# A change to a kernel

A Trainium2 kernel in raw Bass. Each change is traced through the code before it is run; then its result is given, and at the end why.

## The inputs

From the reference program:

~~~python
D_MODEL = 2048
BATCH = 1
SEQ = 1024
DEPTH = 1
MIX_WIDTH = D_MODEL
LRU_WIDTH = MIX_WIDTH // 2
LRU_BLOCKS = 8
LRU_BLOCK_DIM = LRU_WIDTH // LRU_BLOCKS
CONV_WIDTH = 4
LRU_C = 8.0
ATT_WIDTH = MIX_WIDTH - LRU_WIDTH
ATT_HEADS = 8
HEAD_DIM = ATT_WIDTH // ATT_HEADS
KV_LATENT = 256
IDX_HEADS = 16
IDX_DIM = 64
INDEX_TOPK = 256
Q_BLOCK = 128
REL_BUCKETS = 32
REL_MAX_DIST = 128
EPS = 1e-6
IN_SIZES = (
    LRU_WIDTH,
    LRU_WIDTH,
    ATT_HEADS * HEAD_DIM,
    KV_LATENT,
    ATT_WIDTH,
    IDX_HEADS * IDX_DIM,
    IDX_DIM,
    IDX_HEADS,
)
IN_COLS = sum(IN_SIZES)
IN_SPLITS = tuple(int(v) for v in np.cumsum(IN_SIZES)[:-1])
kernel_name = "hymba_rglru_dsa_hybrid"
_drawn_inputs = setup_inputs
def setup_inputs(seed: int = 0) -> dict:
    key = jax.random.key(seed)
    ks = jax.random.split(key, 20)
    f32 = jnp.float32
    nrm = lambda k, shape, scale: jax.random.normal(k, shape, f32) * scale
    a0 = jax.random.uniform(ks[9], (DEPTH, LRU_WIDTH), f32, 0.9, 0.999)
    s0 = a0 ** (1.0 / LRU_C)
    lam = jnp.log(s0) - jnp.log1p(-s0)
    return {
        "x": nrm(ks[0], (BATCH, SEQ, D_MODEL), 1.0),
        "norm_g": 1.0 + nrm(ks[1], (DEPTH, D_MODEL), 0.02),
        "w_in": nrm(ks[2], (DEPTH, D_MODEL, IN_COLS), D_MODEL ** -0.5),
        "conv_w": nrm(ks[3], (DEPTH, CONV_WIDTH, LRU_WIDTH), CONV_WIDTH ** -0.5),
        "conv_b": nrm(ks[4], (DEPTH, LRU_WIDTH), 0.01),
        "lru_wa": nrm(ks[5], (DEPTH, LRU_BLOCKS, LRU_BLOCK_DIM, LRU_BLOCK_DIM), LRU_BLOCK_DIM ** -0.5),
        "lru_ba": nrm(ks[6], (DEPTH, LRU_WIDTH), 0.01),
        "lru_wx": nrm(ks[7], (DEPTH, LRU_BLOCKS, LRU_BLOCK_DIM, LRU_BLOCK_DIM), LRU_BLOCK_DIM ** -0.5),
        "lru_bx": nrm(ks[8], (DEPTH, LRU_WIDTH), 0.01),
        "lru_lambda": lam,
        "ckv_norm_g": 1.0 + nrm(ks[10], (DEPTH, KV_LATENT), 0.02),
        "idx_k_norm_g": 1.0 + nrm(ks[11], (DEPTH, IDX_DIM), 0.02),
        "idx_k_norm_b": nrm(ks[12], (DEPTH, IDX_DIM), 0.01),
        "w_uk": nrm(ks[13], (DEPTH, ATT_HEADS, HEAD_DIM, KV_LATENT), HEAD_DIM ** -0.5),
        "w_uv": nrm(ks[14], (DEPTH, ATT_HEADS, KV_LATENT, HEAD_DIM), KV_LATENT ** -0.5),
        "w_out": nrm(ks[15], (DEPTH, MIX_WIDTH, D_MODEL), MIX_WIDTH ** -0.5),
        "rel_bias": nrm(ks[16], (REL_BUCKETS, ATT_HEADS), 0.5),
        "final_norm_g": 1.0 + nrm(ks[17], (D_MODEL,), 0.02),
    }
def setup_inputs(seed=0):
    import zlib
    import numpy as np
    out = dict(_drawn_inputs(seed))
    spreads = {}
    factors = {'norm_g': 4.841,
     'conv_b': 10.77,
     'lru_ba': 64.0,
     'lru_bx': 64.0,
     'ckv_norm_g': 8.0,
     'idx_k_norm_g': 8.0,
     'idx_k_norm_b': 8.0,
     'final_norm_g': 8.002}
    for name, (base, spread) in spreads.items():
        noise = np.random.default_rng([zlib.crc32(name.encode()), seed]).standard_normal(out[name].shape)
        drawn = base * np.exp(spread * noise) if base else spread * noise
        out[name] = __import__('jax').numpy.asarray(drawn.astype(out[name].dtype))
    for name, factor in factors.items():
        out[name] = (out[name] * factor).astype(out[name].dtype)
    return out
~~~

## The kernel

This version passes the check below. Parts that the changes do not touch are left out, as marked.

~~~python
import math
from contextlib import ExitStack
import concourse.bass as bass
from concourse import mybir
F32 = mybir.dt.float32
F32R = mybir.dt.float32r
BF16 = mybir.dt.bfloat16
ALU = mybir.AluOpType
ACT = mybir.ActivationFunctionType
AX = mybir.AxisListType
ds = bass.ds
P = 128
D = 2048
S = 1024
KT = D // P
QB = S // P
LRU = 1024
G = LRU // P
CONV = 4
NH = 8
HD = 128
C = 256
CT = C // P
IH = 16
ID = 64
TOPK = 256
BUCKETS = 32
MAX_DIST = 128
EPS = 1e-6
NT = 512
COL_XA, COL_GA, COL_Q, COL_CKV, COL_GB, COL_QI, COL_KI = 0, 1024, 2048, 3072, 3328, 4352, 5376
KW = ID + IH
PIECES = 4
PK = KT // PIECES
T_KW, T_C, T_QI, T_LRU, T_ATT = 0, 1, 3, 11, 27
TILES = 43
PARS = (CONV + 4) * G + CT + 2
XB = 4
AHEAD = 3
FIRST_SCORED = TOPK // P
UNITS = 2 * (QB - FIRST_SCORED)
FULL = sum((q + 1) * P for q in range(QB))
OFF = [P * q * (q + 1) // 2 for q in range(QB)]
SCORED = FULL - OFF[FIRST_SCORED]
NEG = -3.0e38
TAKEN = -3.38e38
BIG = 1.0e30
ROUNDS = TOPK // 8
BR = 3 * P
OC = 512
OCH = D // OC
OPK = 2
OP = KT // OPK
HALF_T = 4
def off(q):
    return OFF[q] - OFF[FIRST_SCORED]
class Tally:
    def __init__(self, sem):
        self.sem, self.base, self.n = sem, 0, 0
    def did(self, ins):
        ins.then_inc(self.sem, 1)
        self.n += 1
        return self.base + self.n
    def now(self):
        return self.base + self.n
    def enter(self, i, per):
        self.start, self.per = self.base + self.n, per
        self.base, self.n = self.start + i * per, 0
    def leave(self, count):
        assert self.n == self.per, (self.n, self.per)
        self.base, self.n = self.start + count * self.per, 0
def layer(nc, a, out):
    x, w_in, w_out = a["x"][0], a["w_in"][0], a["w_out"][0]
    yl_d = nc.dram_tensor("y_lru_dram", [G, P, S], F32).ap()
    q_d = nc.dram_tensor("q_dram", [NH, P, S], F32).ap()
    gate_d = nc.dram_tensor("gate_dram", [NH, P, S], F32).ap()
    c_d = nc.dram_tensor("c_dram", [CT, P, S], F32).ap()
    wk_d = nc.dram_tensor("wuk_dram", [NH, P, CT, HD], F32).ap()
    bias_h = nc.dram_tensor("bias_rows", [NH, P * BR], F32)
    bias_d = bias_h.ap()
    ctx = ExitStack()
    with ctx:
        def sem(name):
            return ctx.enter_context(nc.semaphore(name))
        def alloc(stack):
            return lambda name, shape, dt=F32: stack.enter_context(nc.sbuf_tensor(name, shape, dt))
        sb = alloc(ctx)
        hT_hi = sb("hT_hi", [P, KT, S], F32R)
        hT_lo = sb("hT_lo", [P, KT, S], F32R)
        ident = sb("ident", [P, P])
# ... lines 91 to 107 left out
        w_hi = sbp("w_hi", [P, PIECES, PK, P], F32R)
        w_lo = sbp("w_lo", [P, PIECES, PK, P], F32R)
        p0 = ExitStack()
        s0 = alloc(p0)
        xin = s0("xin", [P, XB, D])
# ... lines 113 to 156 left out
        th = sC("th", [P, S])
# ... lines 158 to 179 left out
        before = 4 * (CT * S + 6 * S + 21 * P + 14 * 2 * P + 4 * P + 4 * CT * HD + 4 * P + 2 * P)
# ... lines 181 to 187 left out
        wo_raw = s4("wo_raw", [P, 4, OPK, OC])
        gf_bc = s4("gf_bc", [P, D])
        wo_lo = s4("wo_lo", [P, 2, OPK, OC], F32R)
        res01 = s4("res01", [P, 2, D])
        s4("wo_pad", [P, P])
        wo_hi = s4("wo_hi", [P, 2, OPK, OC], F32R)
# ... lines 194 to 199 left out
        PS = [ctx.enter_context(nc.psum_tensor(f"ps{i}", [P, S], F32)) for i in range(4)]
        PJ, X = PS[0:2], PS[2:4]
        PROB_AT = [15 * P, 16 * P, 18 * P, 8 * P, 0, 15 * P, 8 * P, 0]
        prob = [prob_sb[:, PROB_AT[q]:PROB_AT[q] + (q + 1) * P] for q in range(QB)]
        LG = [PS[0][:, 0:NT], PS[0][:, NT:S], PS[1][:, 0:NT], PS[1][:, NT:S], PS[2], PS[0], PS[1], PS[2]]
        LAST = [3, 4, 4, 5, 5, 4, 3, 3]
# ... lines 206 to 225 left out
        x_norm = sem("x_norm")
        x_tp = sem("x_tp")
        h_hi = sem("h_hi")
        h_lo = sem("h_lo")
        w_in_s = [sem(f"w_in{j}") for j in range(PIECES)]
        w_hi_s = sem("w_hi_s")
        w_lo_s = sem("w_lo_s")
# ... lines 233 to 290 left out
        wo_in = [sem(f"wo_in{i}") for i in range(4)]
        wo_hi_s = sem("wo_hi_s")
        wo_lo_s = sem("wo_lo_s")
        wo_used = sem("wo_used")
        gf_in = sem("gf_in")
        res_in = sem("res_in")
        o_mm = sem("o_mm")
        o_add = sem("o_add")
# ... lines 299 to 302 left out
        out_st = [sem(f"out_st{q}") for q in range(HALF_T)]
        act_step = sem("act_step")
        dve_step = sem("dve_step")
        pool_step = sem("pool_step")
        def cols(t0, step=0, i=0):
            return ds(t0 + step * i, P)
        def w_rows(c0, n):
            v = w_in.rearrange("(j k p) e -> j p k e", j=PIECES, p=P)
            return [v[j, :, :, ds(c0, n)] for j in range(PIECES)]
        block = ctx.enter_context(nc.Block())
        @block.sync
        def _(sp):
            def weights(t, c0, n=P):
                for j, src in enumerate(w_rows(c0, n)):
                    sp.wait_ge(w_lo_s, 4 * t + j + 1)
                    sp.dma_start(w_raw[:, j, :, 0:n], src).then_inc(w_in_s[j], 16)
            def x_load(i):
                sp.dma_start(xin[:, i, :], x[i * P:(i + 1) * P, :]).then_inc(x_in[i], 16)
            x_load(0)
            sp.dma_start(g_bc[:, :], a["norm_g"].broadcast_to([P, D])).then_inc(g_in, 16)
# ... lines 323 to 337 left out
            sp.wait_ge(bias_cp, 1)
            sp.wait_ge(x_norm, QB - 1)
            sp.dma_start(bias_d.rearrange("h (p m) -> h p m", p=P),
                         bias_sb[:, :].rearrange("h (o m) -> h o m", o=1).broadcast_to([NH, P, BR])).then_inc(bias_st, 16)
# ... lines 342 to 351 left out
            def lru_loads(g):
                weights(T_LRU + 2 * g, COL_XA + g * P)
                weights(T_LRU + 1 + 2 * g, COL_GA + g * P)
            def gate_loads(g):
                sp.wait_ge(gates_mm, g + 1)
                sp.dma_start(w_gates[:, 0, :], a["lru_wa"][0, ds(g, 1)].rearrange("o i j -> (o i) j")
                             ).then_inc(gw_in, 16)
                sp.dma_start(w_gates[:, 1, :], a["lru_wx"][0, ds(g, 1)].rearrange("o i j -> (o i) j")
                             ).then_inc(gw_in, 16)
# ... lines 361 to 368 left out
            def att_loads(h):
                weights(T_ATT + 2 * h, COL_Q + h * P)
                weights(T_ATT + 1 + 2 * h, COL_GB + h * P)
            def att_stores(h):
                sp.wait_ge(pj_free[1], h + T_ATT // 2 + 2)
                sp.dma_start(q_d[ds(h, 1)].rearrange("o p s -> (o p) s"), av[:, :]).then_inc(q_st, 16)
                sp.wait_ge(pj_free[0], h + (T_ATT + 1) // 2 + 2)
                sp.dma_start(gate_d[ds(h, 1)].rearrange("o p s -> (o p) s"), rg[:, :]).then_inc(gate_st, 16)
# ... lines 377 to 389 left out
            def kv_loads(h, p):
                sp.dma_start(wk[p][:, :, :], wk_d[ds(h, 1)].rearrange("o p t d -> (o p) t d")).then_inc(kv_ld[p], 16)
                sp.dma_start(wv[p][:, :, :], a["w_uv"][0, ds(h, 1)].rearrange("o (t p) d -> (o p) t d", p=P)
                             ).then_inc(kv_ld[p], 16)
            def qb_loads(h, p):
                sp.dma_start(qT[p][:, :], q_d[ds(h, 1)].rearrange("o p s -> (o p) s")).then_inc(qb_ld[p], 16)
                src = bias_d[ds(h, 1), P - 1:P - 1 + P * (BR - 1)].rearrange("o (p m) -> (o p) m", p=P)[:, 0:2 * P]
                sp.dma_start(tb[p][:, :], src).then_inc(qb_ld[p], 16)
            def tail_loads(h):
                for k in range(2):
                    sp.wait_ge(yl_lo, 2 * h + k + 1)
                    sp.dma_start(yl_raw[:, :], yl_d[ds(h, 1), :, k * NT:(k + 1) * NT].rearrange(
                        "o p s -> (o p) s")).then_inc(yl_ld, 16)
            def head_loads(h, p):
                sp.wait_ge(kv_mm_s, 4 * h - 4)
                kv_loads(h, p)
                sp.wait_ge(lg_used, 8 * h - 8)
                qb_loads(h, p)
                tail_loads(h - 1)
# ... lines 409 to 427 left out
            def out_weights(cg, chunk, js=range(OP)):
                for j in js:
                    sp.wait_ge(wo_lo_s, 8 * cg + j + 1)
                    sp.dma_start(wo_raw[:, j % 4, :, :], v_out[j, :, :, ds(chunk * OC, OC)]
                                 ).then_inc(wo_in[j % 4], 16)
            sp.wait_ge(kv_mm_s, 4 * NH)
            out_weights(0, 0, range(2))
# ... lines 435 to 439 left out
            sp.wait_ge(y_att, 4 * NH + 1)
            def token_rows(th, q):
                return slice((th * HALF_T + q) * P, (th * HALF_T + q + 1) * P)
            def residual(th, q):
                sp.dma_start(res[q], x[token_rows(th, q), :]).then_inc(res_in, 16)
            def stores(th):
                for q in range(HALF_T):
                    sp.wait_ge(f_out, HALF_T * th + q + 1)
                    sp.dma_start(out[0, token_rows(th, q), :], res[q]).then_inc(out_st[q], 16)
            for q in range(HALF_T):
                residual(0, q)
# ... lines 451 to 457 left out
            for q in range(HALF_T):
                sp.wait_ge(out_st[q], 16)
                residual(1, q)
                if q == 1:
                    out_weights(OCH + 1, 1, range(2))
            out_weights(OCH + 1, 1, range(2, OP))
            with sp.Fori(2, OCH) as c:
                out_weights(c + OCH, c)
            stores(1)
            for q in range(HALF_T):
                sp.wait_ge(out_st[q], 32)
        @block.gpsimd
        def _(pool):
            nc.gpsimd.sem_inc(w_lo_s, PIECES)
            nc.gpsimd.sem_inc(wo_lo_s, 4)
            step = Tally(pool_step)
            nc.gpsimd.memset(ident[:, :], 0.0).then_inc(pool_step, 1)
            nc.gpsimd.memset(causal[:, :], 0.0).then_inc(pool_step, 1)
            pool.wait_ge(pool_step, 2)
            nc.gpsimd.affine_select(out=ident[:, :], in_=ident[:, :], compare_op=ALU.not_equal, fill=1.0,
                                    base=0, pattern=[[-1, P]], channel_multiplier=1).then_inc(id_made, 1)
            nc.gpsimd.affine_select(out=causal[:, :], in_=causal[:, :], compare_op=ALU.is_ge, fill=NEG,
                                    base=0, pattern=[[-1, P]], channel_multiplier=1).then_inc(consts, 1)
            for i in range(QB - XB):
                pool.wait_ge(x_tp, 2 * i + 2)
                pool.dma_start(xin[:, i, :], x[(i + XB) * P:(i + XB + 1) * P, :]).then_inc(x_rest[i], 16)
            def low(t, n=P):
                for j in range(PIECES):
                    pool.wait_ge(w_hi_s, 4 * t + j + 1)
                    nc.gpsimd.tensor_tensor(w_lo[:, j, :, 0:n], w_raw[:, j, :, 0:n],
                                            w_hi[:, j, :, 0:n].bitcast(F32), ALU.subtract).then_inc(w_lo_s, 1)
            low(T_KW, KW)
            with pool.Fori(1, TILES) as t:
                low(t)
            pool.wait_ge(gate_st, 16 * (NH + 1))
            pool.wait_ge(wuk_st, 32)
            with pool.Fori(0, NH) as h:
                for r in range(4):
                    pool.wait_ge(o_used, 4 * h + r + 3)
                    pool.dma_start(gate[:, r % 2, :], gate_d[ds(h, 1), :, 2 * r * P:2 * (r + 1) * P].rearrange(
                        "o p s -> (o p) s")).then_inc(gate_ld[r % 2], 16)
            pool.wait_ge(p_tp, 8 * NH + 3)
            with pool.Fori(0, 2 * OCH) as c:
                for j in range(OP):
                    pool.wait_ge(wo_hi_s, 8 * c + j + 1)
                    nc.gpsimd.tensor_tensor(wo_lo[:, j % 2, :, :], wo_raw[:, j % 4, :, :],
                                            wo_hi[:, j % 2, :, :].bitcast(F32), ALU.subtract).then_inc(wo_lo_s, 1)
        @block.scalar
        def _(act):
            nc.scalar.sem_inc(ix_relu, 2)
            nc.scalar.sem_inc(pj_free[0], 1)
            nc.scalar.sem_inc(pj_free[1], 1)
            nc.scalar.sem_inc(p_cp, 4)
            nc.scalar.sem_inc(o_sq, 1)
# ... lines 512 to 517 left out
            def square(i):
                act.wait_ge(x_in[i] if i < XB else x_rest[i - XB], 16)
                step.did(nc.scalar.activation(junk[:, :], xin[:, i % XB, :], ACT.Square,
                                              accum_out=stat[:, i % XB:i % XB + 1]))
            def root_x(i):
                act.wait_ge(act_step, i + 2)
                nc.scalar.activation(stat[:, XB + i % XB:XB + i % XB + 1], stat[:, i % XB:i % XB + 1], ACT.Sqrt,
                                     scale=1.0 / D, bias=eps[:, :]).then_inc(x_sd, 1)
            def high_x(i):
                for j in range(2):
                    act.wait_ge(x_tp, 2 * i + j + 1)
                    nc.scalar.activation(
                        hT_hi[:, 8 * j:8 * j + 8, i * P:(i + 1) * P],
                        PS[2 * (i % 2) + j][:, :].rearrange("p (t s) -> p t s", s=P), ACT.Copy).then_inc(h_hi, 1)
            def high(t, js=range(PIECES), n=P):
                for j in js:
                    act.wait_ge(w_in_s[j], 16 * t + 16)
                    act.wait_ge(w_used, 4 * t + j + 1)
                    nc.scalar.activation(w_hi[:, j, :, 0:n], w_raw[:, j, :, 0:n], ACT.Copy).then_inc(w_hi_s, 1)
            act.wait_ge(eps_made, 1)
            s = step.did(nc.scalar.activation(junk[:, 0:1], eps[:, :], ACT.Sqrt))
# ... lines 539 to 542 left out
            act.wait_ge(bias_mm, 1)
            nc.scalar.activation(bias_sb[:, :], X[0][0:NH, 0:BR], ACT.Copy).then_inc(bias_cp, 1)
            for i in range(QB):
                if i + 1 < QB:
                    root_x(i + 1)
                if i + 2 < QB:
                    square(i + 2)
                if i == QB - 1:
                    high(0, n=KW)
                high_x(i)
            high(1)
            act.wait_ge(small_tp, 1)
            nc.scalar.activation(par_t[:, :], X[1][:, 0:PARS], ACT.Copy).then_inc(small_cp, 1)
            act.wait_ge(bias_st, 16)
            act.wait_ge(w_used, done(0))
            nc.scalar.activation(kw_sb[:, :], PJ[0][0:KW, :], ACT.Copy).then_inc(pj_free[0], 1)
            high(2)
            act.wait_ge(w_used, done(1))
            nc.scalar.activation(c_sb[:, 0, :], PJ[1][:, :], ACT.Copy).then_inc(pj_free[1], 1)
            act.wait_ge(pj_free[1], 2)
            nc.scalar.activation(c_sq[:, 0, :], c_sb[:, 0, :], ACT.Square).then_inc(c_sq_s, 1)
# ... lines 564 to 566 left out
            act.wait_ge(w_used, done(2))
            nc.scalar.activation(c_sb[:, 1, :], PJ[0][:, :], ACT.Copy).then_inc(pj_free[0], 1)
            act.wait_ge(pj_free[0], 3)
            nc.scalar.activation(c_sq[:, 1, :], c_sb[:, 1, :], ACT.Square).then_inc(c_sq_s, 1)
# ... lines 571 to 575 left out
            act.wait_ge(k_ln, 1)
            nc.scalar.activation(ki_hi[0:ID, :], k_t[:, :], ACT.Copy).then_inc(k_ln, 1)
            nc.scalar.activation(ki_hi[ID:P, :], k_t[:, :], ACT.Copy).then_inc(k_ln, 1)
            high(4)
            act.wait_ge(sp_in, 1)
# ... lines 581 to 584 left out
            act.wait_ge(w_tp, 1)
            def stacks(t, par):
                act.wait_ge(w_used, done(t))
                act.wait_ge(ix_mm, t * UNITS - UNITS * (T_QI - 1))
                nc.scalar.activation(stack_a[par][0:ID, :], PJ[par][0:ID, :], ACT.Copy).then_inc(st_hi, 1)
                nc.scalar.activation(stack_b[par][ID:P, :], PJ[par][ID:P, :], ACT.Copy).then_inc(st_hi, 1)
            def relus(t, ms):
                for m in ms:
                    q = FIRST_SCORED + m % (UNITS // 2)
                    w = (q + 1) * P
                    k = t * UNITS + (m - UNITS * T_QI)
                    act.wait_ge(ix_mm, k + 1 + 2 * UNITS)
                    act.wait_ge(ix_acc, k + 7)
                    nc.scalar.activation(relu[m % 2][:, 0:w], X[m % 2][:, 0:w], ACT.Relu).then_inc(ix_relu, 1)
            def act_b(t, par):
                stacks(t - 1, 1 - par)
                for j in range(PIECES):
                    high(t + 1, [j])
                    relus(t - 1, range(min(4 * j, UNITS), min(4 * j + 4, UNITS)))
# ... lines 604 to 638 left out
            def att(h, last):
                high(h * 2 + (T_ATT + 1))
                act.wait_ge(w_used, h * 8 + done(T_ATT))
                act.wait_ge(q_st, h * 16 + 16)
                nc.scalar.activation(av[:, :], PJ[1][:, :], ACT.Copy, scale=-HD ** -0.5).then_inc(pj_free[1], 1)
                if not last:
                    high(h * 2 + (T_ATT + 2))
                act.wait_ge(w_used, h * 8 + done(T_ATT + 1))
                act.wait_ge(pj_free[0], h + (T_ATT + 1) // 2 + 1)
                nc.scalar.activation(ig[:, :], PJ[0][:, :], ACT.Sigmoid).then_inc(d_sig, 1)
# ... lines 649 to 658 left out
            def kv(h, p, part):
                for k in range(2):
                    act.wait_ge(kv_mm_s, 4 * h + 2 * part + k + 1)
                    src = X[1][:, k * NT:(k + 1) * NT]
                    if part == 0:
                        dst = kT[p][:, k * NT:(k + 1) * NT]
                    else:
                        dst, src = vN[p][:, 4 * k:4 * k + 4, :], src.rearrange("p (t d) -> p t d", d=HD)
                    nc.scalar.activation(dst, src, ACT.Copy).then_inc(kv_cp, 1)
            def softexp(h, q):
                act.wait_ge(lg_used, 8 * h + q + 1)
                nc.scalar.activation(prob[q], prob[q], ACT.Exp, scale=-1.0,
                                     bias=sums[:, q, 0:1], accum_out=sums[:, q, 1:2]).then_inc(p_exp, 1)
            def p_copy(h, q):
                act.wait_ge(p_tp, 8 * h + q + 4)
                if q % 2 == 0:
                    act.wait_ge(ro_mm, 4 * h + q // 2 + 3)
                nc.scalar.activation(pT[(q // 2) % 2][:, 0:q + 1, (q % 2) * P:(q % 2) * P + P],
                                     LG[q][:, 0:(q + 1) * P].rearrange("p (t s) -> p t s", s=P),
                                     ACT.Copy).then_inc(p_cp, 1)
# ... lines 679 to 705 left out
            act_head(7, 1, last=True)
            def out_high(cg, js):
                for j in js:
                    act.wait_ge(wo_in[j % 4], 32 * cg + 16 * (j // 4) + 16)
                    act.wait_ge(wo_used, 8 * cg + j + 1)
                    nc.scalar.activation(wo_hi[:, j % 2, :, :], wo_raw[:, j % 4, :, :], ACT.Copy
                                         ).then_inc(wo_hi_s, 1)
            def squares(cg, c, half=None):
                for q in range(HALF_T):
                    act.wait_ge(o_add, 4 * cg + q + 9)
                    act.wait_ge(o_sq, 4 * cg + q + 1)
                    nc.scalar.activation(junk4[:, :], res[q][:, ds(c * OC, OC)], ACT.Square,
                                         accum_out=ssq[:, q, ds(c, 1)]).then_inc(o_sq, 1)
                    if half == 1 and q > 0:
                        root_mean(q - 1, 1)
                if half == 0:
                    root_mean(0, HALF_T)
                if half == 1:
                    root_mean(HALF_T - 1, 1)
            def root_mean(q, n):
                act.wait_ge(f_tot, 1 if n > 1 else q + 2)
                nc.scalar.activation(fstat[:, 1, q:q + n], fstat[:, 0, q:q + n], ACT.Sqrt, scale=1.0 / D,
                                     bias=eps[:, :]).then_inc(f_sd, 1)
            out_high(0, range(2))
            for half in range(2):
                with act.Fori(0, OCH - 1) as c:
                    out_high(c + OCH * half, range(2, OP))
                    out_high(c + (OCH * half + 1), range(2))
                    squares(c + OCH * half, c)
                out_high(OCH * half + OCH - 1, range(2, OP))
                if half == 0:
                    out_high(OCH, range(2))
                squares(OCH * half + OCH - 1, OCH - 1, half)
        @block.tensor
        def _(pe):
            nc.tensor.sem_inc(w_used, PIECES)
            nc.tensor.sem_inc(wo_used, 2)
            nc.tensor.sem_inc(ix_mm, 2 * UNITS)
            nc.tensor.sem_inc(gates_mm, 1)
            nc.tensor.sem_inc(p_tp, 3)
            nc.tensor.sem_inc(ro_mm, 4)
            pe.wait_ge(bias_in, 32)
            nc.tensor.matmul(X[0][0:NH, 0:BR], rel[:, :], onehot[:, :], start=True, stop=True).then_inc(bias_mm, 1)
            pe.wait_ge(id_made, 1)
            pe.wait_ge(bias_cp, 1)
            with pe.Fori(0, QB // XB) as k:
                for u in range(XB):
                    pe.wait_ge(x_norm, k * XB + u + 1)
                    for j in range(2):
                        pe.wait_ge(h_lo, k * (2 * XB) + 2 * u + j + 1)
                        for n in range(8):
                            last = nc.tensor.transpose(PS[2 * (u % 2) + j][:, n * P:(n + 1) * P],
                                                       xin[:, u, (8 * j + n) * P:(8 * j + n + 1) * P], ident[:, :])
                        last.then_inc(x_tp, 1)
            pe.wait_ge(h_lo, 4 + 2 * QB)
            def project_tile(t, par, turn, m=P, between=None):
                pe.wait_ge(pj_free[par], turn + 1)
                for j in range(PIECES):
                    pe.wait_ge(w_lo_s, 4 * t + j + 1 + PIECES)
                    for k in range(PK):
                        kt = j * PK + k
                        for n in range(2):
                            o = PJ[par][0:m, n * NT:(n + 1) * NT]
                            hi, lo = hT_hi[:, kt, n * NT:(n + 1) * NT], hT_lo[:, kt, n * NT:(n + 1) * NT]
                            whi, wlo = w_hi[:, j, k, 0:m], w_lo[:, j, k, 0:m]
                            end = kt == KT - 1
                            nc.tensor.matmul(o, wlo, hi, start=(kt == 0), stop=False)
                            nc.tensor.matmul(o, whi, lo, start=False, stop=False)
                            last = nc.tensor.matmul(o, whi, hi, start=False, stop=end)
                        if k == PK - 1:
                            last.then_inc(w_used, 1)
                        if between:
                            between(kt)
            project_tile(0, 0, 0, m=KW)
            pe.wait_ge(small_in, 16 * 8)
            nc.tensor.transpose(X[1][:, 0:PARS], par_rows[:, :], ident[0:PARS, 0:PARS]).then_inc(small_tp, 1)
            project_tile(1, 1, 0)
            pe.wait_ge(small_cp, 1)
            pe.wait_ge(pj_free[0], 2)
            pe.wait_ge(ones_made, 1)
# ... lines 786 to 806 left out
            last.then_inc(c_var, 1)
            def score(t, par, turn, ms, first=False):
                for m in ms:
                    q = FIRST_SCORED + m % (UNITS // 2)
# ... lines 811 to 827 left out
            def step_b(t, par, turn, first=False):
                before = turn - 1 + par
                project_tile(t, par, turn, between=lambda kt: score(
                    t - 1, 1 - par, before, range(kt - 3, kt - 2) if 3 <= kt < UNITS + 3 else [], first))
# ... lines 832 to 836 left out
            def lru(g, first=False):
                if not first:
                    project_tile(g * 2 + T_LRU, 1, g + T_LRU // 2)
                project_tile(g * 2 + (T_LRU + 1), 0, g + (T_LRU + 1) // 2)
                pe.wait_ge(pj_free[1], g + T_LRU // 2 + 2)
                pe.wait_ge(gw_in, g * 32 + 32)
                pe.wait_ge(i_sig, g + 1)
                for k in range(2):
                    for n in range(2):
                        last = nc.tensor.matmul(X[k][:, n * NT:(n + 1) * NT], w_gates[:, k, :],
                                                xc[:, n * NT:(n + 1) * NT], start=True, stop=True)
                last.then_inc(gates_mm, 1)
# ... lines 849 to 883 left out
            def logits(h, q, p, turn):
                w = (q + 1) * P
                if q == 0:
                    pe.wait_ge(qb_ld[p], turn * 32 + 32)
                    pe.wait_ge(kv_cp, 4 * h + 2)
                pe.wait_ge(p_cp, 8 * h + q + 5 - LAST[q])
                for n in range(0, w, NT):
                    e = min(n + NT, w)
                    last = nc.tensor.matmul(LG[q][:, n:e], qT[p][:, q * P:(q + 1) * P], kT[p][:, n:e],
                                            start=True, stop=True)
                last.then_inc(lg_mm, 1)
            def turn_p(h, q):
                pe.wait_ge(p_norm, 8 * h + q + 1)
                for t in range(q + 1):
                    last = nc.tensor.transpose(LG[q][:, t * P:(t + 1) * P], prob[q][:, t * P:(t + 1) * P],
                                               ident[:, :])
                last.then_inc(p_tp, 1)
# ... lines 901 to 914 left out
            def pe_head(h, p, turn_next, last=False):
                for q in range(QB):
                    if q > 0:
                        turn_p(h, q)
                    if q in (3, 4, 6):
                        read_out(h, {3: 0, 4: 1, 6: 2}[q], p, last)
                    if 0 < q < QB - AHEAD:
                        logits(h, q + AHEAD, p, None)
                    elif q == 6 and not last:
                        logits(h + 1, 0, 1 - p, turn_next)
                        logits(h + 1, 1, 1 - p, turn_next)
                    elif q == 7 and not last:
                        logits(h + 1, 2, 1 - p, turn_next)
                        turn_p(h + 1, 0)
                        logits(h + 1, 3, 1 - p, turn_next)
                    if q < 2 and not last:
                        kv_mm(h + 1, 1 - p, q, turn_next)
                read_out(h, 3, p, last)
# ... lines 933 to 949 left out
                pe_head(i * 2, 0, i)
                pe_head(i * 2 + 1, 1, i + 1)
            pe_head(6, 0, 3)
            pe_head(7, 1, None, last=True)
            def banks(u, q):
                return PS[2 * u + q // 2][:, (q % 2) * NT:(q % 2) * NT + OC]
            def out_chunk(cg, th, u):
                for j in range(OP):
                    pe.wait_ge(wo_lo_s, 8 * cg + j + 5)
                    for q in range(HALF_T):
                        if j == 0:
                            pe.wait_ge(o_add, 4 * cg + q + 1)
                        tok = slice((th * HALF_T + q) * P, (th * HALF_T + q + 1) * P)
                        for k in range(OPK):
                            kt = j * OPK + k
                            o = banks(u, q)
                            nc.tensor.matmul(o, hT_lo[:, kt, tok], wo_hi[:, j % 2, k, :], start=(kt == 0), stop=False)
                            nc.tensor.matmul(o, hT_hi[:, kt, tok], wo_lo[:, j % 2, k, :], start=False, stop=False)
                            last = nc.tensor.matmul(o, hT_hi[:, kt, tok], wo_hi[:, j % 2, k, :],
                                                    start=False, stop=(kt == KT - 1))
                        if j == OP - 1 and q < HALF_T - 1:
                            last.then_inc(o_mm, 1)
                    last.then_inc(wo_used, 1)
            pe.wait_ge(y_att, 4 * NH + 1)
            pe.wait_ge(yl_lo, 1 + 2 * G)
            for th in range(2):
                with pe.Fori(0, 2) as i:
                    out_chunk(i * 2 + OCH * th, th, 0)
                    out_chunk(i * 2 + (OCH * th + 1), th, 1)
        @block.vector
        def _(dve):
            nc.vector.sem_inc(h_lo, 4)
            nc.vector.sem_inc(ix_acc, 8)
            nc.vector.sem_inc(y_lru, 1)
            nc.vector.sem_inc(o_used, 4)
# ... lines 985 to 989 left out
            def chain(ins):
                dve.wait_ge(dve_step, step.did(ins))
            def hold():
                nc.vector.memset(pause[:, :], 0.0)
# ... lines 994 to 996 left out
            def norm_x(i):
                dve.wait_ge(x_sd, i + 1)
                root, inverse = (stat[:, k * XB + i % XB:k * XB + i % XB + 1] for k in (1, 2))
                chain(nc.vector.reciprocal(inverse, root))
                stt(xin[:, i % XB, :], xin[:, i % XB, :], inverse, g_bc[:, :], ALU.mult, ALU.mult
                    ).then_inc(x_norm, 1)
            def low_x(i):
                for j in range(2):
                    dve.wait_ge(h_hi, 2 * i + j + 1)
                    part = (slice(None), slice(8 * j, 8 * j + 8), slice(i * P, (i + 1) * P))
                    tt(hT_lo[part], PS[2 * (i % 2) + j][:, :].rearrange("p (t s) -> p t s", s=P),
                       hT_hi[part].bitcast(F32), ALU.subtract).then_inc(h_lo, 1)
            norm_x(0)
            for i in range(QB):
                if i + 1 < QB:
                    norm_x(i + 1)
                low_x(i)
            dve.wait_ge(x_tp, 2 * QB)
            dve.wait_ge(bias_st, 16)
            chain(nc.vector.memset(ones_k[:, :], 1.0 / ID))
# ... lines 1017 to 1025 left out
            chain(nc.vector.tensor_scalar(sp_t[:, 2, :], sp_t[:, 4, :], 0.0, None, ALU.max))
            tt(sp_t[:, 0, :], sp_t[:, 4, :], lam, ALU.min).then_inc(sp_in, 1)
            dve.wait_ge(k_mean, 1)
            tt(kw_sb[0:ID, :], kw_sb[0:ID, :], X[0][0:ID, :], ALU.subtract).then_inc(k_dev, 1)
            dve.wait_ge(k_sd, 1)
            chain(nc.vector.reciprocal(k_t[:, :], k_t[:, :]))
            tt(kw_sb[0:ID, :], kw_sb[0:ID, :], k_t[:, :], ALU.mult).then_inc(k_nrm, 1)
            dve.wait_ge(w_tp, 1)
            nc.vector.tensor_scalar(w_nat[:, :, :], X[0][:, 0:QB * IH].rearrange("p (q h) -> p q h", h=IH),
                                    IH ** -0.5 * ID ** -0.5, None, ALU.mult).then_inc(w_nat_s, 1)
            dve.wait_ge(k_ln, 3)
            tt(ki_lo[0:ID, :], k_t[:, :], ki_hi[0:ID, :].bitcast(F32), ALU.subtract).then_inc(ki_done, 1)
            tt(ki_lo[ID:P, :], k_t[:, :], ki_hi[0:ID, :].bitcast(F32), ALU.subtract).then_inc(ki_done, 1)
            dve.wait_ge(sp_exp, 1)
            z, s_, q_, p_ = (sp_t[:, k, :] for k in (1, 3, 4, 0))
# ... lines 1041 to 1051 left out
            def stacks(t, par):
                dve.wait_ge(st_hi, t * 2 - 2 * (T_QI - 1))
                tt(stack_a[par][ID:P, :], PJ[par][0:ID, :], stack_a[par][0:ID, :].bitcast(F32), ALU.subtract)
                tt(stack_b[par][0:ID, :], PJ[par][ID:P, :], stack_b[par][ID:P, :].bitcast(F32), ALU.subtract
                   ).then_inc(pj_free[par], 1)
            def norm_latent(j):
                tok = slice(j * S // 4, (j + 1) * S // 4)
                if j == 0:
                    dve.wait_ge(c_sd, 1)
                chain(nc.vector.reciprocal(c_rs[:, tok], c_rs[:, tok]))
                for t in range(CT):
                    stt(c_sb[:, t, tok], c_sb[:, t, tok], c_g[:, t:t + 1], c_rs[:, tok], ALU.mult, ALU.mult
                        ).then_inc(c_done, 1)
# ... lines 1065 to 1077 left out
            def dve_b(t, par, first=False):
                stacks(t - 1, 1 - par)
                add_scores(t - 1, first)
# ... lines 1081 to 1087 left out
            def top_rounds(n):
                for _ in range(n):
                    for q in range(FIRST_SCORED, QB):
                        found = step.did(nc.vector.max(top8[:, q, :], scores[:, off(q):off(q) + (q + 1) * P]))
                    dve.wait_ge(dve_step, found)
                    hold()
                    for q in range(FIRST_SCORED, QB):
                        left = scores[:, off(q):off(q) + (q + 1) * P]
                        marked = step.did(nc.vector.match_replace(left, top8[:, q, :], left, TAKEN))
                    dve.wait_ge(dve_step, marked)
                    hold()
# ... lines 1099 to 1124 left out
            def finish_gate(h):
                dve.wait_ge(d_sig, h + 1)
                dve.wait_ge(gate_st, h * 16 + 16)
                tt(rg[:, :], PJ[0][:, :], ig[:, :], ALU.mult).then_inc(pj_free[0], 1)
# ... lines 1129 to 1156 left out
            def normalise(h, q):
                dve.wait_ge(p_exp, 8 * h + q + 1)
                chain(nc.vector.reciprocal(sums[:, q, 2:3], sums[:, q, 1:2]))
                nc.vector.tensor_scalar(prob[q], prob[q], sums[:, q, 2:3], None, ALU.mult).then_inc(p_norm, 1)
            def gated(h, r):
                dve.wait_ge(ro_mm, 4 * h + r + 5)
                dve.wait_ge(gate_ld[r % 2], h * 32 + 16 * (r // 2) + 16)
                dve.wait_ge(y_att, 4 * h + r + 1)
                tok = slice(2 * r * P, 2 * (r + 1) * P)
                tt(yf[:, :], X[1][:, (r % 2) * NT:(r % 2) * NT + 2 * P], gate[:, r % 2, :], ALU.mult).then_inc(o_used, 1)
                dve.wait_ge(o_used, 4 * h + r + 5)
                y3 = yf[:, :].rearrange("p (o s) -> p o s", o=1)
                chain(nc.vector.tensor_copy(hT_hi[:, ds(h + G, 1), tok], y3))
                tt(hT_lo[:, ds(h + G, 1), tok], y3, hT_hi[:, ds(h + G, 1), tok].bitcast(F32), ALU.subtract
                   ).then_inc(y_att, 1)
            def low_y(h, k):
                dve.wait_ge(yl_hi, 2 * h + k + 1)
                piece = (slice(None), ds(h, 1), slice(k * NT, (k + 1) * NT))
                tt(hT_lo[piece], yl_raw[:, :].rearrange("p (o s) -> p o s", o=1),
                   hT_hi[piece].bitcast(F32), ALU.subtract).then_inc(yl_lo, 1)
# ... lines 1177 to 1205 left out
                step.leave(3)
            dve_head(6, 0, 3)
            dve_head(7, 1, None, last=True)
            dve.wait_ge(y_att, 4 * NH + 1)
            def add_residual(cg, c, u, half=None):
                for q in range(HALF_T):
                    if q < HALF_T - 1:
                        dve.wait_ge(o_mm, cg * (HALF_T - 1) + q + 1)
                    else:
                        dve.wait_ge(wo_used, cg * OP + OP + 2)
                    r = res[q][:, ds(c * OC, OC)]
                    tt(r, PS[2 * u + q // 2][:, (q % 2) * NT:(q % 2) * NT + OC], r, ALU.add).then_inc(o_add, 1)
                    if half == 1 and q > 0:
                        final_norm(cg, q - 1, 1)
                if half == 0:
                    final_norm(cg, 0, HALF_T)
                if half == 1:
                    final_norm(cg, HALF_T - 1, 1)
            def final_norm(cg, q, n):
                dve.wait_ge(o_sq, 4 * cg + q + n + 1)
                nc.vector.reduce_sum(fstat[:, 0, q:q + n], ssq[:, q:q + n, :], AX.X).then_inc(f_tot, 1)
                dve.wait_ge(f_sd, 1 if n > 1 else q + 2)
                chain(nc.vector.reciprocal(fstat[:, 2, q:q + n], fstat[:, 1, q:q + n]))
                for k in range(q, q + n):
                    stt(res[k], res[k], fstat[:, 2, k:k + 1], gf_bc[:, :], ALU.mult, ALU.mult).then_inc(f_out, 1)
            dve.wait_ge(gf_in, 16)
            for half in range(2):
                dve.wait_ge(res_in, 64 * (half + 1))
                with dve.Fori(0, OCH // 2 - 1) as i:
                    for u in range(2):
# ... lines 1236 to 1238 left out
def distance_buckets():
    import numpy as np
    dist = np.maximum(2 * P - 1 - np.arange(BR), 0)
    exact = BUCKETS // 2
    far = exact + (np.log(np.maximum(dist, 1) / exact) / math.log(MAX_DIST / exact)
                   * (BUCKETS - exact)).astype(np.int64)
    bucket = np.where(dist < exact, dist, np.minimum(far, BUCKETS - 1))
    hot = (np.arange(BUCKETS)[:, None] == bucket[None, :]).astype(np.float32)
    hot[BUCKETS - 1] -= 1.0
    return np.ascontiguousarray(-hot)
_INS = ["x", "norm_g", "w_in", "conv_w", "conv_b", "lru_wa", "lru_ba", "lru_wx", "lru_bx", "lru_lambda",
        "ckv_norm_g", "idx_k_norm_g", "idx_k_norm_b", "w_uk", "w_uv", "w_out", "rel_bias", "final_norm_g"]
def kernel(**inputs):
# ... lines 1252 to 1258 left out
    for name, v in values.items():
        arrays[f"in_{name}"] = v
        aps[name] = nc.dram_tensor(f"in_{name}", v.shape, mybir.dt.from_np(v.dtype), kind="ExternalInput").ap()
    out = nc.dram_tensor("out_0", (1, S, D), F32, kind="ExternalOutput").ap()
# ... lines 1263 to 1266 left out
~~~

## The check

Each version is built for the chip and then run in the instruction-level simulator with its race detector on. The run must end, and the outputs must be finite and agree with the reference within bounds. A version can fail by a data race, a semaphore race, a deadlock, NaN or inf, wrong values, a read of memory that it has not written, or a refusal by the build. The simulator fills memory that was never written with NaN and refuses most reads of bytes that still belong to an earlier tile. The race detector takes semaphore waits and drains, with what follows from them, as order. Queue order serves between TensorE's matmuls and transposes, except in the row-tile case below; on another engine it does not order a compute instruction's write after an earlier compute instruction's read, whatever the distance. It also counts as data races, when nothing orders them, two engines on one PSUM bank and 32-partition quadrant, reads included; two matmuls from different row tiles of one tiling mode into one bank and quadrant; and two Pool instructions in which different Q7 cores both read or both write the same 16 partitions, the cores being counted from each operand's start partition. A wait on an engine's compute instruction covers its earlier compute instructions. Most reads of SBUF or PSUM bytes last written under another tensor's name are refused, padding included.

## Change 1, to the kernel above

~~~diff
--- before.py
+++ after.py
@@ -52,6 +52,7 @@
 OPK = 2
 OP = KT // OPK
 HALF_T = 4
+CHUNKS = 2 * OCH
 def off(q):
     return OFF[q] - OFF[FIRST_SCORED]
 class Tally:
@@ -306,6 +307,13 @@
         pool_step = sem("pool_step")
         def cols(t0, step=0, i=0):
             return ds(t0 + step * i, P)
+        def x_bank(i, j):
+            return (PS[2 * (i % 2) + j] if i < XB else X[j])[:, :]
+        def out_piece(n):
+            j = n // 2
+            if n % 2 == 0:
+                return wo_hi[:, j % 2, :, :], wo_lo[:, j % 2, :, :]
+            return hT_hi[:, OPK * j:OPK * (j + 1), 0:OC], hT_lo[:, OPK * j:OPK * (j + 1), 0:OC]
         def w_rows(c0, n):
             v = w_in.rearrange("(j k p) e -> j p k e", j=PIECES, p=P)
             return [v[j, :, :, ds(c0, n)] for j in range(PIECES)]
@@ -461,8 +469,10 @@
                 if q == 1:
                     out_weights(OCH + 1, 1, range(2))
             out_weights(OCH + 1, 1, range(2, OP))
-            with sp.Fori(2, OCH) as c:
-                out_weights(c + OCH, c)
+            for n in range(2 * OP):
+                sp.wait_ge(wo_lo_s, OP * (CHUNKS - 2) + n + 1)
+                sp.dma_start(wo_raw[:, n % 4, :, :], v_out[n // 2, :, :, (OCH - 2 + n % 2) * OC:(OCH - 1 + n % 2) * OC]
+                             ).then_inc(wo_in[n % 4], 16)
             stores(1)
             for q in range(HALF_T):
                 sp.wait_ge(out_st[q], 32)
@@ -497,11 +507,15 @@
                     pool.dma_start(gate[:, r % 2, :], gate_d[ds(h, 1), :, 2 * r * P:2 * (r + 1) * P].rearrange(
                         "o p s -> (o p) s")).then_inc(gate_ld[r % 2], 16)
             pool.wait_ge(p_tp, 8 * NH + 3)
-            with pool.Fori(0, 2 * OCH) as c:
+            with pool.Fori(0, CHUNKS - 2) as c:
                 for j in range(OP):
                     pool.wait_ge(wo_hi_s, 8 * c + j + 1)
                     nc.gpsimd.tensor_tensor(wo_lo[:, j % 2, :, :], wo_raw[:, j % 4, :, :],
                                             wo_hi[:, j % 2, :, :].bitcast(F32), ALU.subtract).then_inc(wo_lo_s, 1)
+            for n in range(2 * OP):
+                pool.wait_ge(wo_hi_s, OP * (CHUNKS - 2) + n + 1)
+                hi, lo = out_piece(n)
+                nc.gpsimd.tensor_tensor(lo, wo_raw[:, n % 4, :, :], hi.bitcast(F32), ALU.subtract).then_inc(wo_lo_s, 1)
         @block.scalar
         def _(act):
             nc.scalar.sem_inc(ix_relu, 2)
@@ -528,7 +542,7 @@
                     act.wait_ge(x_tp, 2 * i + j + 1)
                     nc.scalar.activation(
                         hT_hi[:, 8 * j:8 * j + 8, i * P:(i + 1) * P],
-                        PS[2 * (i % 2) + j][:, :].rearrange("p (t s) -> p t s", s=P), ACT.Copy).then_inc(h_hi, 1)
+                        x_bank(i, j).rearrange("p (t s) -> p t s", s=P), ACT.Copy).then_inc(h_hi, 1)
             def high(t, js=range(PIECES), n=P):
                 for j in js:
                     act.wait_ge(w_in_s[j], 16 * t + 16)
@@ -547,9 +561,9 @@
                     root_x(i + 1)
                 if i + 2 < QB:
                     square(i + 2)
-                if i == QB - 1:
+                high_x(i)
+                if i == XB - 2:
                     high(0, n=KW)
-                high_x(i)
             high(1)
             act.wait_ge(small_tp, 1)
             nc.scalar.activation(par_t[:, :], X[1][:, 0:PARS], ACT.Copy).then_inc(small_cp, 1)
@@ -716,26 +730,38 @@
                     act.wait_ge(o_sq, 4 * cg + q + 1)
                     nc.scalar.activation(junk4[:, :], res[q][:, ds(c * OC, OC)], ACT.Square,
                                          accum_out=ssq[:, q, ds(c, 1)]).then_inc(o_sq, 1)
-                    if half == 1 and q > 0:
-                        root_mean(q - 1, 1)
+                    if half == 1:
+                        root_mean(q, 1)
                 if half == 0:
                     root_mean(0, HALF_T)
-                if half == 1:
-                    root_mean(HALF_T - 1, 1)
             def root_mean(q, n):
                 act.wait_ge(f_tot, 1 if n > 1 else q + 2)
                 nc.scalar.activation(fstat[:, 1, q:q + n], fstat[:, 0, q:q + n], ACT.Sqrt, scale=1.0 / D,
                                      bias=eps[:, :]).then_inc(f_sd, 1)
             out_high(0, range(2))
-            for half in range(2):
-                with act.Fori(0, OCH - 1) as c:
-                    out_high(c + OCH * half, range(2, OP))
-                    out_high(c + (OCH * half + 1), range(2))
-                    squares(c + OCH * half, c)
-                out_high(OCH * half + OCH - 1, range(2, OP))
-                if half == 0:
-                    out_high(OCH, range(2))
-                squares(OCH * half + OCH - 1, OCH - 1, half)
+            def last_high(ns):
+                for n in ns:
+                    act.wait_ge(wo_in[n % 4], 32 * (CHUNKS - 2) + 16 * (n // 4) + 16)
+                    if n % 2 == 0:
+                        act.wait_ge(wo_used, OP * (CHUNKS - 2) + n // 2 + 1)
+                    nc.scalar.activation(out_piece(n)[0], wo_raw[:, n % 4, :, :], ACT.Copy).then_inc(wo_hi_s, 1)
+            with act.Fori(0, OCH - 1) as c:
+                out_high(c, range(2, OP))
+                out_high(c + 1, range(2))
+                squares(c, c)
+            out_high(OCH - 1, range(2, OP))
+            out_high(OCH, range(2))
+            squares(OCH - 1, OCH - 1, 0)
+            with act.Fori(0, OCH - 3) as c:
+                out_high(c + OCH, range(2, OP))
+                out_high(c + (OCH + 1), range(2))
+                squares(c + OCH, c)
+            out_high(CHUNKS - 3, range(2, OP))
+            last_high(range(4))
+            squares(CHUNKS - 3, OCH - 3)
+            last_high(range(4, 2 * OP))
+            squares(CHUNKS - 2, OCH - 2)
+            squares(CHUNKS - 1, OCH - 1, 1)
         @block.tensor
         def _(pe):
             nc.tensor.sem_inc(w_used, PIECES)
@@ -748,35 +774,42 @@
             nc.tensor.matmul(X[0][0:NH, 0:BR], rel[:, :], onehot[:, :], start=True, stop=True).then_inc(bias_mm, 1)
             pe.wait_ge(id_made, 1)
             pe.wait_ge(bias_cp, 1)
-            with pe.Fori(0, QB // XB) as k:
-                for u in range(XB):
-                    pe.wait_ge(x_norm, k * XB + u + 1)
-                    for j in range(2):
-                        pe.wait_ge(h_lo, k * (2 * XB) + 2 * u + j + 1)
-                        for n in range(8):
-                            last = nc.tensor.transpose(PS[2 * (u % 2) + j][:, n * P:(n + 1) * P],
-                                                       xin[:, u, (8 * j + n) * P:(8 * j + n + 1) * P], ident[:, :])
-                        last.then_inc(x_tp, 1)
+            def triple(o, j, k, n, m):
+                kt = j * PK + k
+                hi, lo = hT_hi[:, kt, n * NT:(n + 1) * NT], hT_lo[:, kt, n * NT:(n + 1) * NT]
+                whi, wlo = w_hi[:, j, k, 0:m], w_lo[:, j, k, 0:m]
+                nc.tensor.matmul(o, wlo, hi, start=(kt == 0), stop=False)
+                nc.tensor.matmul(o, whi, lo, start=False, stop=False)
+                return nc.tensor.matmul(o, whi, hi, start=False, stop=(kt == KT - 1))
+            def turn_x(i):
+                pe.wait_ge(x_norm, i + 1)
+                for j in range(2):
+                    pe.wait_ge(h_lo, 2 * i + j + (1 if i <= XB else 3))
+                    for n in range(8):
+                        last = nc.tensor.transpose(x_bank(i, j)[:, n * P:(n + 1) * P],
+                                                   xin[:, i % XB, (8 * j + n) * P:(8 * j + n + 1) * P], ident[:, :])
+                    last.then_inc(x_tp, 1)
+            for i in range(QB):
+                turn_x(i)
+                if i >= XB:
+                    pe.wait_ge(h_lo, 4 + 2 * XB)
+                    pe.wait_ge(w_lo_s, i - XB + 1 + PIECES)
+                    for k in range(PK):
+                        triple(PJ[0][0:KW, 0:NT], i - XB, k, 0, KW)
             pe.wait_ge(h_lo, 4 + 2 * QB)
-            def project_tile(t, par, turn, m=P, between=None):
+            def project_tile(t, par, turn, m=P, between=None, ns=range(2)):
                 pe.wait_ge(pj_free[par], turn + 1)
                 for j in range(PIECES):
                     pe.wait_ge(w_lo_s, 4 * t + j + 1 + PIECES)
                     for k in range(PK):
                         kt = j * PK + k
-                        for n in range(2):
-                            o = PJ[par][0:m, n * NT:(n + 1) * NT]
-                            hi, lo = hT_hi[:, kt, n * NT:(n + 1) * NT], hT_lo[:, kt, n * NT:(n + 1) * NT]
-                            whi, wlo = w_hi[:, j, k, 0:m], w_lo[:, j, k, 0:m]
-                            end = kt == KT - 1
-                            nc.tensor.matmul(o, wlo, hi, start=(kt == 0), stop=False)
-                            nc.tensor.matmul(o, whi, lo, start=False, stop=False)
-                            last = nc.tensor.matmul(o, whi, hi, start=False, stop=end)
+                        for n in ns:
+                            last = triple(PJ[par][0:m, n * NT:(n + 1) * NT], j, k, n, m)
                         if k == PK - 1:
                             last.then_inc(w_used, 1)
                         if between:
                             between(kt)
-            project_tile(0, 0, 0, m=KW)
+            project_tile(0, 0, 0, m=KW, ns=[1])
             pe.wait_ge(small_in, 16 * 8)
             nc.tensor.transpose(X[1][:, 0:PARS], par_rows[:, :], ident[0:PARS, 0:PARS]).then_inc(small_tp, 1)
             project_tile(1, 1, 0)
@@ -953,9 +986,9 @@
             pe_head(7, 1, None, last=True)
             def banks(u, q):
                 return PS[2 * u + q // 2][:, (q % 2) * NT:(q % 2) * NT + OC]
-            def out_chunk(cg, th, u):
+            def out_chunk(cg, th, u, step=1):
                 for j in range(OP):
-                    pe.wait_ge(wo_lo_s, 8 * cg + j + 5)
+                    pe.wait_ge(wo_lo_s, 8 * cg + step * j + 5)
                     for q in range(HALF_T):
                         if j == 0:
                             pe.wait_ge(o_add, 4 * cg + q + 1)
@@ -972,10 +1005,24 @@
                     last.then_inc(wo_used, 1)
             pe.wait_ge(y_att, 4 * NH + 1)
             pe.wait_ge(yl_lo, 1 + 2 * G)
-            for th in range(2):
-                with pe.Fori(0, 2) as i:
-                    out_chunk(i * 2 + OCH * th, th, 0)
-                    out_chunk(i * 2 + (OCH * th + 1), th, 1)
+            with pe.Fori(0, 2) as i:
+                out_chunk(i * 2, 0, 0)
+                out_chunk(i * 2 + 1, 0, 1)
+            out_chunk(CHUNKS - 4, 1, 0)
+            out_chunk(CHUNKS - 3, 1, 1)
+            out_chunk(CHUNKS - 2, 1, 0, step=2)
+            for q in range(HALF_T):
+                pe.wait_ge(o_add, 4 * (CHUNKS - 1) + q + 1)
+                for kt in range(KT):
+                    if q == 0 and kt % OPK == 0:
+                        pe.wait_ge(wo_lo_s, OP * (CHUNKS - 2) + 2 * (kt // OPK) + 6)
+                    tok = slice((HALF_T + q) * P, (HALF_T + q + 1) * P)
+                    whi, wlo = hT_hi[:, kt, 0:OC], hT_lo[:, kt, 0:OC]
+                    o = banks(1, q)
+                    nc.tensor.matmul(o, hT_lo[:, kt, tok], whi, start=(kt == 0), stop=False)
+                    nc.tensor.matmul(o, hT_hi[:, kt, tok], wlo, start=False, stop=False)
+                    last = nc.tensor.matmul(o, hT_hi[:, kt, tok], whi, start=False, stop=(kt == KT - 1))
+                last.then_inc(o_mm, 1)
         @block.vector
         def _(dve):
             nc.vector.sem_inc(h_lo, 4)
@@ -1004,7 +1051,7 @@
                 for j in range(2):
                     dve.wait_ge(h_hi, 2 * i + j + 1)
                     part = (slice(None), slice(8 * j, 8 * j + 8), slice(i * P, (i + 1) * P))
-                    tt(hT_lo[part], PS[2 * (i % 2) + j][:, :].rearrange("p (t s) -> p t s", s=P),
+                    tt(hT_lo[part], x_bank(i, j).rearrange("p (t s) -> p t s", s=P),
                        hT_hi[part].bitcast(F32), ALU.subtract).then_inc(h_lo, 1)
             norm_x(0)
             for i in range(QB):
@@ -1209,18 +1256,16 @@
             dve.wait_ge(y_att, 4 * NH + 1)
             def add_residual(cg, c, u, half=None):
                 for q in range(HALF_T):
-                    if q < HALF_T - 1:
+                    if q < HALF_T - 1 or half == 1:
                         dve.wait_ge(o_mm, cg * (HALF_T - 1) + q + 1)
                     else:
                         dve.wait_ge(wo_used, cg * OP + OP + 2)
                     r = res[q][:, ds(c * OC, OC)]
                     tt(r, PS[2 * u + q // 2][:, (q % 2) * NT:(q % 2) * NT + OC], r, ALU.add).then_inc(o_add, 1)
-                    if half == 1 and q > 0:
-                        final_norm(cg, q - 1, 1)
+                    if half == 1:
+                        final_norm(cg, q, 1)
                 if half == 0:
                     final_norm(cg, 0, HALF_T)
-                if half == 1:
-                    final_norm(cg, HALF_T - 1, 1)
             def final_norm(cg, q, n):
                 dve.wait_ge(o_sq, 4 * cg + q + n + 1)
                 nc.vector.reduce_sum(fstat[:, 0, q:q + n], ssq[:, q:q + n, :], AX.X).then_inc(f_tot, 1)
~~~

### Trace

1. Hunks in diff order.
- `CHUNKS = 8`.
- `x_bank(i, j)`: `PS[2*(i%2)+j]` for i < 4, else `X[j]`, which is `PS[2+j]`. `out_piece(n)`: even n gives wo_hi/wo_lo slots, odd n gives columns 0:512 of hT_hi/hT_lo.
- SP: the last two output chunks load as 16 alternating pieces through `wo_raw[:, n % 4]`, `wo_lo_s`, `wo_in`.
- Pool: the loop is cut to 6 chunks, then 16 pieces follow.
- ACT: `high_x` uses `x_bank`; `high(0, n=KW)` moves from i = 7 to after `high_x(2)`; `squares` is rearranged; `last_high` is added.
- PE: the Fori of transposes becomes `turn_x(0..7)`, with the first half of tile 0 placed between; the second half keeps `project_tile(..., ns=[1])`; the final chunk goes q-outer and increments `o_mm` four times.
- DVE: `low_x` uses `x_bank`; `add_residual` and the last `final_norm` run per q.

2. Weight pieces on SP. Global piece N = 48 + n waits `wo_lo_s >= 48 + n + 1`. The semaphore starts at 4 (`sem_inc(wo_lo_s, 4)`), so this needs N - 3 pieces done, that is piece N - 4, the previous tenant of `wo_raw` slot n % 4. For n = 0: 49 means piece 44. For n = 15: 64 means piece 59. This closes. ACT's wait `wo_in[n%4] >= 192 + 16*(n//4) + 16` matches six chunks of two loads per slot: n = 0 gives 208, n = 15 gives 256.

3. Does ACT overwrite wo_hi or hT columns still in use? For n = 0, `wo_used >= 49` with a start of 2 means 47 increments, so chunk 5 piece j = 6 is done, the last user of slot 0. For n = 2, 50 means chunk 5 j = 7. For n = 1, hT_hi 0:512 holds tokens 0 to 511, last read by `out_chunk` for cg 0 to 3; n = 0's wait already covers those 32 increments. Pool's writes to wo_lo and hT_lo follow `wo_hi_s >= 48 + n + 1`, raised by ACT after that wait. Closed.

4. PE at the tail. cg = 6 with step 2 waits `wo_lo_s >= 48 + 2j + 5`, which is 4 plus pieces through 48 + 2j: right. The last chunk waits `48 + 2j + 6`, pieces through 48 + 2j + 1: right. `o_mm` for cg = 7 is awaited at 21 + q + 1, with 21 from seven chunks and then one per q: 22 to 25. `wo_used` for cg = 6 is awaited at 58 = 2 + 56. `o_sq` starts at 1 and `final_norm(7, q, 1)` needs 30 + q, reached after square q of chunk 7. The initial increment of `o_add` is in left-out lines; the existing wait offsets (+9 for ACT, +1 for PE) imply 8, and 4*7 + q + 1 then names cg 5's add q, the earlier tenant of `banks(1, q)`.

5. Could the tail stall? ACT runs `last_high(range(4, 16))` before `squares(6)`. Piece n = 14 needs `wo_used >= 56`, 54 increments, so cg 6 through j = 5. PE's cg 6 needs only cg 4's adds and the Pool pieces, and those adds do not wait for squares. The chain runs forward.

6. The first half of tile 0. At i = 4..7 PE waits `h_lo >= 12`. With a start of 4 that is eight `low_x` increments, so blocks 0 to 3 are complete in hT_hi and hT_lo, exactly columns 0:512. `PS[0]`'s last transposed block is i = 2, also covered. `w_lo_s >= i - 4 + 5` is piece j = i - 4 done. The two halves sit in different banks of PS[0], so each `start` clears its own bank only. The second half waits `pj_free[0] >= 1`, set initially.

7. Moved `high(0)`. It needs the tile 0 loads on SP before `sp.wait_ge(x_norm, QB - 1)`, since ACT's later `root_x` feeds that count. The SP lines before it are left out, so this stays undecided and is not counted.

8. PSUM reuse by `turn_x`. The wait is `h_lo >= 2*i + j + (1 if i <= XB else 3)`. `low_x(b)` part j raises h_lo to 4 + 2b + j + 1.
- i = 0, 1: targets 1+j and 3+j; banks are first used here by transposes. With the start of 4, no earlier block is required (`bias_cp` is awaited for X[0]).
- i = 2: bank `PS[0+j]`, previous tenant block 0, needs 5 + j; the wait is 5 + j.
- i = 3: bank `PS[2+j]`, tenant block 1, needs 7 + j; the wait is 7 + j.
- i = 5: bank `X[j]`, tenant block 4, needs 13 + j; the wait is 10 + j + 3 = 13 + j. i = 7: needs 17 + j; the wait is 17 + j.
- i = 4: bank `X[j] = PS[2+j]`. Block 3 is odd, so its transposes went to `PS[2*1+j]`, the same tensors. The need is 4 + 6 + j + 1 = 11 + j. The wait, since 4 <= XB, is 9 + j, which only names `low_x(2)`.

9. Does another wait order block 4's transposes after the reads of block 3?
- `x_norm >= 5`: DVE's loop at i = 3 runs `norm_x(4)` and only then `low_x(3)`. So count 5 does not cover `low_x(3)`.
- `norm_x(4)` waits `x_sd >= 5` from `root_x(4)`; ACT at i = 3 issues `root_x(4)`, `square(5)`, then `high_x(3)`. So ACT's read of block 3 is not covered either.
- PE's `h_lo >= 12` comes after `turn_x(4)` in program order, too late for it.
- Block 4's reload of xin slot 0 hangs on `x_tp >= 2`, unrelated to block 3.
Nothing orders PE's write of PS[2] and PS[3] for block 4 after `high_x(3)` (ACT read) and `low_x(3)` (DVE read). The Trainium skill's PSUM page says a TensorE write against a ScalarE or VectorE access to one bank and quadrant is a collision the chip does not arbitrate. Here it is also an overwrite of data not yet consumed. The old code alternated bank pairs, where 2i + j + 1 was exact; moving block 4 onto block 3's pair makes it two short.

10. Weighing. The tail rotation, the split of tile 0 and the `o_mm` counts close. The missing order at i = 4 does not depend on schedule: no chain of waits exists, and it is met in the input stage before any output arithmetic. Wrong hT values for tokens 384 to 511 could follow, but the detector meets the unordered PSUM accesses first. The order of SP's early loads remains unseen and ranks below. The expected result is a data race on PS[2]/PS[3] at block 4.

Verdict before the run: it fails with a data race (chance of passing: 4 in 100).

### Result

The version failed with a data race.

~~~text
PsumBankConflict: PSUM bank conflict (core 0): PE WRITE(ps2) and the earlier Activation READ(ps2) both use PSUM bank 4, partitions 0-31, and nothing orders them: the earlier instruction is Activation instruction #24 and engine PE is only synchronized with Activation instructions through #22.
Prior Instruction I-979 : ACT Activation wait:S[x_tp]>=7 out=[dt.float32r@hT_hi_set+384:[[16384, 128], [1024, 8], [1, 128]]] in=[dt.float32@ps2_set:[[1024, 128], [1, 1024]], 0, 1, 0] func=ActivationFunctionType.Copy  update:S[h_hi]++1
Current Instruction I-2471 :  PE Matmult wait:S[h_lo]>=9 out=[dt.float32@ps2_set:[[1024, 128], [1, 128]]] in=[dt.float32@ident_set:[[128, 128], [1, 128]], dt.float32@xin_set:[[8192, 128], [1, 128]]] start_tensor_calc=True stop_tensor_calc=True is_transpose=True tile_size=(128, 128) tile_position=(0, 0) 
~~~

## Trying a fix

Steps 8 and 9 found this. The message's PE write of `ps2` waiting `h_lo` >= 9 is block 4, j = 0; the Activation read waiting `x_tp` >= 7, offset 384, is `high_x(3)`. The offset 3 must begin at `i == XB`, giving 11 + j.

~~~diff
--- before.py
+++ after.py
@@ -785,5 +785,5 @@
                 pe.wait_ge(x_norm, i + 1)
                 for j in range(2):
-                    pe.wait_ge(h_lo, 2 * i + j + (1 if i <= XB else 3))
+                    pe.wait_ge(h_lo, 2 * i + j + (1 if i < XB else 3))
                     for n in range(8):
                         last = nc.tensor.transpose(x_bank(i, j)[:, n * P:(n + 1) * P],
~~~

For i = 4 the wait becomes 11 + j, which is `low_x(3)` part j, itself behind `high_x(3)` through `h_hi`; blocks 5 to 7 already wait for their banks' last readers. No cycle arises: `low_x(3)` needs only block 3's transposes. PE reaching block 4 means `root_x(4)` ran, so the moved `high(0)` did not stall there. Left over is the unexercised tail with its left-out DVE lines, whose printed counts agree. Chance of passing: 88 in 100.

The patched version passed the check.

The run confirms the one-token patch in the simulator; it was not run on a chip. The patch cures the fault and gives up only an unsafe overlap of block 4's transposes with block 3's reads. "`low_x(3)` needs only block 3's transposes" is false: DVE issues `norm_x(4)` first, and `high_x(3)` follows `root_x(4)` and `square(5)`, whose reloads need `x_tp` of at most 4. `high_x(3)` also follows the moved `high(0, n=KW)`, whose early SP loads are in left-out lines; that it does not stall rests on the runs. The tail passed, but no run tested it alone.

## Why change 1 failed

The rule that decides is the check's: two engines on one PSUM bank and 32-partition quadrant need an order between them, reads included. The Trainium skill's PSUM page agrees: a TensorE write overlapping another engine's access collides without arbitration. A chip could also have block 3 overwritten before it is read.

Before the change, blocks alternated bank pairs throughout, so block 4 reused block 2's pair and 9 + j was exact.

The trace in hindsight. Steps 8 and 9 decided it, and both hold: one found the short count, the other ruled out the remaining orders.

Step 5's "those adds do not wait for squares" is too broad: chunk 4's adds follow `dve.wait_ge(res_in, 64 * (half + 1))`, and those residual loads wait for the first half's stores and so, through `final_norm`, for the squares of chunk 3. ACT issues these squares before `last_high`, so the step's conclusion stands. Step 4's start value of `o_add` was inferred from wait offsets, its line being left out. Step 7 stayed open on SP's left-out early loads. The patched version leaves those lines alone and passes, so in the simulator the moved `high(0, n=KW)` does not deadlock and the tail does not race. The trace named no second fault; the overwrite in step 9 and the wrong values in step 10 are consequences of the same missing order.

To carry over. When a PSUM rotation switches bank pairs partway through, recount at the first tile after the switch which tile last held that bank, and check that the wait reaches that tile's last reader on every engine.
